# A change to a kernel

A Trainium2 kernel in raw Bass. Each change is traced through the code before it is run; then its result is given, and at the end why.

## The inputs

From the reference program:

~~~python
D_MODEL = 2048
BATCH = 1
SEQ = 256
DEPTH = 1
N_META = 16
CONV_W = D_MODEL // 2
N_CONV_GROUPS = 16
CONV_K = 3
RWKV_W = D_MODEL // 2
HEAD_N = 64
N_RWKV_HEADS = RWKV_W // HEAD_N
DECAY_LORA = 96
AAA_LORA = 96
GATE_LORA = 256
D_FF = 5632
FFN_K = 3
RMS_EPS = 1e-6
GN_EPS = 64e-5
DECAY_SCALE = math.exp(-0.5)
CONV_COLS = 3 * CONV_W
RWKV_COLS = 3 * RWKV_W + DECAY_LORA + AAA_LORA + GATE_LORA
IN_COLS = CONV_COLS + RWKV_COLS
N_MIXERS = 4
HEAD_DIM = 64
N_HEADS = D_MODEL // HEAD_DIM
N_KV_HEADS = N_HEADS // 4
GQA_GROUP = N_HEADS // N_KV_HEADS
WINDOW = 128
Q_BLOCK = 128
DIFF_HEADS = D_MODEL // (2 * HEAD_DIM)
DIFF_V_DIM = 2 * HEAD_DIM
HGRN_HEAD_DIM = 128
HGRN_HEADS = D_MODEL // HGRN_HEAD_DIM
HGRN_CHUNK = 64
IDX_HEADS = 16
IDX_DIM = 64
TOPK_MAX = 256
CONV_WIDTH = 3
NUM_BUCKETS = 32
MAX_DISTANCE = 128
N_SWA = len(range(0, DEPTH, N_MIXERS))
N_DIFF = len(range(1, DEPTH, N_MIXERS))
N_HGRN = len(range(2, DEPTH, N_MIXERS))
SWA_IN = sum(SWA_SPLITS)
def setup_inputs(seed=0):
    out = dict(first_inputs(seed))
    for name, value in second_inputs(seed + 1).items():
        if name != "x":
            out[name + "_2"] = value
    return out
def setup_inputs(seed=0):
    import zlib
    import numpy as np
    out = dict(_drawn_inputs(seed))
    spreads = {}
    factors = {'w_decay_up': 8.0, 'k_k': 7.489, 'ln_x_b': 3.223, 'swa_sinks_2': 5.346}
    for name, (base, spread) in spreads.items():
        noise = np.random.default_rng([zlib.crc32(name.encode()), seed]).standard_normal(out[name].shape)
        drawn = base * np.exp(spread * noise) if base else spread * noise
        out[name] = __import__('jax').numpy.asarray(drawn.astype(out[name].dtype))
    for name, factor in factors.items():
        out[name] = (out[name] * factor).astype(out[name].dtype)
    return out
~~~

## The kernel

This version passes the check below. Parts that the changes do not touch are left out, as marked.

~~~python
import math
from contextlib import ExitStack
import numpy as np
import concourse.bass as bass
from concourse import mybir
F32 = mybir.dt.float32
F32R = mybir.dt.float32r
ALU = mybir.AluOpType
ACT = mybir.ActivationFunctionType
P = 128
D = 2048
KT = D // P
# ... lines 13 to 22 left out
QB = 128
# ... lines 24 to 32 left out
FIRST, GROUPS, CHUNKS = {}, {}, {}
_n = 0
for _name, _g, _c in PROJECTIONS:
    FIRST[_name], GROUPS[_name], CHUNKS[_name] = _n, _g, _c
# ... lines 37 to 75 left out
N_PAIRS = 16
WEAVE = [(2, 2)] * 13 + [(1, 1)] * 3 + [(2, 0), (1, 1)]
WEAVE[12] = (2, 2)
WEAVE_FIRST = FIRST["in2"] + 24
# ... lines 80 to 100 left out
def program(nc, d):
    with ExitStack() as ctx:
# ... lines 103 to 119 left out
        ident = persistent("ident", [P, P])
# ... lines 121 to 199 left out
        vf = region("vf", [P, 4, SEQ], 72704)
        vt = region("vt", [P, 2, 512], 76800)
# ... lines 202 to 204 left out
        SINKW = 2 * (QB + 1) + QB
        sc = region("sc", [P, 2, 2, SINKW], 146432)
        pr = region("pr", [P, 2, 2, SINKW], 152608)
        pt = region("pt", [P, 2, 6, QB], 158784)
# ... lines 209 to 216 left out
        ps = ctx.enter_context(nc.psum_tensor("ps", [P, 8, 512], F32))
# ... lines 218 to 229 left out
        group_read = sem("group_read")
# ... lines 231 to 253 left out
        v_turned, vt_ready, q_first = sem("v_turned"), sem("vt_ready"), sem("q_first")
# ... lines 255 to 304 left out
        def _(sp):
            for name, groups, chunks in PROJECTIONS:
                weights = d[name]
                first = FIRST[name]
# ... lines 309 to 323 left out
        def _(pool):
# ... lines 325 to 330 left out
            for s, (name, n) in enumerate(SUMS):
# ... lines 332 to 365 left out
                if name == "in2":
# ... lines 367 to 369 left out
                    for i in range(N_PAIRS):
# ... lines 371 to 373 left out
                        pool.tensor_copy(sc[:, i % 2, :, QB:2 * QB + 130:QB + 129],
# ... lines 375 to 395 left out
        def _(act):
            def high(n, slot):
# ... lines 398 to 404 left out
                act.activation(wh[:, slot], raw[:, slot], ACT.Copy).then_inc(high_ready, 1)
            def highs(first, count, slot=0):
                if isinstance(first, int):
                    count = clamp(first, count)
                for c in range(count):
                    high(first + c, (slot + c) % RING)
# ... lines 411 to 421 left out
            def x_tile(name, k, t0, gain):
                n = TOKENS[name]
                act.activation(xh[:, k, 0:n], h[:, k, t0:t0 + n], ACT.Copy, scale=vcol(gain, k)).then_inc(x_high, 1)
                square(h[:, k, t0:t0 + n], SQ0[name] + k, n)
            def opening(name, tile):
                first = FIRST[name]
                for c in range(8):
                    tile(2 * c)
                    tile(2 * c + 1)
                    if first:
                        if c >= 2:
                            highs(first + 2 * c, 2, 2 * c % RING)
                        continue
                    if c < 3:
                        highs(1 + c, 1, 1 + c)
                    else:
                        highs(4 + c - 3, 1, (c - 3) % RING)
                if first:
                    highs(first + 16, 1)
                    take_root(name)
                    highs(first + 17, 2, 1)
                else:
                    highs(9, 3, 1)
                    take_root(name)
            def mix_group(name, g, src, n):
                if g == 3:
                    x = OUTPUTS.index(name)
                    for k in range(4):
                        if k < 3:
                            act.wait_ge(tile_done, 3 * x + k + 1)
                        else:
                            act.wait_ge(chunk_used, FIRST[name] + 4 * CHUNKS[name])
                        act.activation(sq_last[:, k, 0:n], ps[:, 4 + k, 0:n], ACT.Square).then_inc(last_sq, 1)
                    highs(kept(name), 1, kept(name) % RING)
                    return
                if name in WIDE:
                    b = 4 * (g % 2)
                    act.wait_ge(chunk_used, FIRST[name] + (g + 1) * CHUNKS[name])
                    act.activation(second[:], ps[:, b:b + 4, SEQ:2 * SEQ], ACT.Copy).then_inc(second_ready, 1)
# ... lines 461 to 463 left out
            def kept(name):
                return min(FIRST[name] + 4 * CHUNKS[name] + RING - 1, N_CHUNKS)
            def plain(name, evacuate, skipped=0, stops={}, ahead=0, late=0):
                first, per = FIRST[name], CHUNKS[name]
                for g in range(skipped, GROUPS[name]):
# ... lines 469 to 478 left out
                    highs(start, head, start % RING)
# ... lines 480 to 483 left out
                    else:
                        highs(start + head, count - head, (start + head) % RING)
# ... lines 486 to 489 left out
            def more(first, count):
                slot = first % RING
                with act.Fori(0, count // RING) as i:
                    highs(i * RING + first, RING, slot)
                highs(first + count // RING * RING, count % RING, slot)
# ... lines 495 to 497 left out
            for dst, src in ((ident, "ident"), (ones, "ones"), (bones, "bones"), (table, "table"), (onehot, "onehot"),
# ... lines 499 to 504 left out
            highs(0, 1)
# ... lines 506 to 512 left out
            highs(12, 8)
# ... lines 514 to 529 left out
            highs(20, 2)
            rates(0)
            highs(22, 3, 2)
            rates(1)
            highs(25, 3, 1)
            highs(28, 2)
            decay_rates(0)
            highs(30, 3, 2)
# ... lines 538 to 540 left out
            highs(33, 3, 1)
            highs(36, 2)
            lengths(0)
            highs(38, 3, 2)
            lengths(1)
            highs(41, 3, 1)
# ... lines 547 to 553 left out
            highs(44, 8)
            act.wait_ge(pre_dve, 3)
            decays(0)
            highs(52, 8)
            def refill(s):
                g = ENDED.get(s - 2)
                if g in (9, 12):
                    half = (g - 9) // 3
                    act.wait_ge(yv_ready, half + 1)
                    act.activation(ych[:, TILE_HALF[half]], bg[:], ACT.Copy).then_inc(y_high, 1)
                for n in USED[s]:
                    high(n + RING, n % RING)
            def squares_of_y(c):
# ... lines 567 to 569 left out
                act.activation(kn[:, :, t0:t0 + n], b[:, :, 0:n], ACT.Copy).then_inc(ysq_ready, 1)
# ... lines 571 to 575 left out
            def gates(half):
                act.wait_ge(pre_pe, 7 + half)
                act.wait_ge(bk_ready, 2 * N_RC)
                act.activation(gate[:, TILE_HALF[half]], ps[:, 0:4, 0:LG], ACT.Copy)
                for f in range(4 * half, 4 * half + 4):
                    last = act.activation(gatew[:, f], ps[:, f % 4, 0:LG], ACT.Copy, scale=vcol("ln_w", f))
                last.then_inc(pre_act, 1)
            for c in range(N_RC):
                n, t0 = CHUNK_LENGTHS[c], T0[c]
                refill(SLOT[c, "gram"])
                if c < LAST:
                    act.wait_ge(k_turned, c + 1)
                    act.activation(kt[:], bank(6), ACT.Copy).then_inc(kt_ready, 1)
                act.wait_ge(vb_turned, c + 1)
                act.activation(vb[:], bank(4), ACT.Copy).then_inc(vb_ready, 1)
                if c < LAST:
                    act.wait_ge(b_turned, c + 1)
                    act.activation(bt[:], bank(5), ACT.Copy).then_inc(bt_ready, 1)
                refill(SLOT[c, "turn"])
                for l in range(1, LEVELS[c]):
                    act.wait_ge(q_done, inner(c, l))
                    act.activation(qb[:], bank(4), ACT.Copy).then_inc(q_ready, 1)
                    if l == 1:
                        act.wait_ge(z_done, c + 1)
                        act.activation(zb[:], bank(7), ACT.Copy).then_inc(zb_ready, 1)
                    if l == 2 and c:
                        squares_of_y(c - 1)
                    if l == 3 and c:
                        spread_of_y(c - 1)
                    if l == 2 and c < LAST:
                        decays(c + 1)
                    if c == LAST and l >= 2:
                        gates(l - 2)
                    refill(SLOT[c, f"P{l}"])
                    refill(SLOT[c, f"J{l}"])
                act.wait_ge(u_done, c + 1)
                act.activation(ub[:], bank(7), ACT.Copy).then_inc(u_ready, 1)
                refill(SLOT[c, "update"])
                act.wait_ge(y_done, c + 1)
                act.activation(kn[:, :, t0:t0 + n], bank(4)[:, :, 0:n], ACT.Copy).then_inc(y_ready, 1)
                refill(SLOT[c, "output"])
                if c == LAST - 1:
                    act.wait_ge(taps_done, 2)
                    act.dma_start(gup[:], d["gup"]).then_inc(gup_landed, 16)
            act.wait_ge(yg_ready, 1)
            act.activation(yrh[:, :, 0:TA - TG], yg[:, :, 0:TA - TG], ACT.Copy).then_inc(y_high, 1)
            squares_of_y(LAST)
            refill(SLOT[LAST, "center"])
            spread_of_y(LAST)
            refill(SLOT[LAST, "var"])
            act.wait_ge(yg_ready, 2)
            act.activation(yrh[:, :, TA - TG:LG], yg[:, :, TA - TG:LG], ACT.Copy).then_inc(y_high, 1)
            act.dma_start(h[:], d["ht"]).then_inc(h_again, 16)
            plain("w_out", lambda g: mix_group("w_out", g, mix, LG), ahead=4, late=4)
            take_root("w_out")
            def residual_tile(name, k, t0, gain, base):
                act.wait_ge(h_ready, base + k + 1)
                x_tile(name, k, t0, gain)
            def feed_forward(name, block2):
                first = FIRST[name]
                P0 = PAIRS if block2 else 0
                def gated(p):
                    if not (isinstance(p, int) and p + P0 == 0):
                        act.wait_ge(av_ready, p + P0)
                    act.wait_ge(cv_ready, p + P0 + 1)
                    act.activation(sg[:], cv[:], ACT.Silu).then_inc(sg_ready, 1)
                def activated(p):
                    act.wait_ge(av_ready, p + P0 + 1)
                    act.activation(acth[:, bass.ds(p * 4, 4), :], av[:], ACT.Copy).then_inc(act_high, 1)
                def pair(p):
                    highs(p * 16 + (first + 12), 3)
                    gated(p)
                    highs(p * 16 + (first + 15), 9, 3)
                    activated(p)
                    highs(p * 16 + (first + 24), 4)
                highs(first + 19, 1, 3)
                gated(0)
                highs(first + 20, 4)
                activated(0)
                highs(first + 24, 4)
                with act.Fori(1, PAIRS) as p:
                    pair(p)
            opening("gate_up", lambda k: residual_tile("gate_up", k, TG, "g_pre_ffn", 0))
            feed_forward("gate_up", False)
            plain("down", lambda g: mix_group("down", g, mixf, SEQ), ahead=8)
            take_root("down")
            opening("in2", lambda k: residual_tile("in2", k, TU, "norm0", 16))
            act.dma_start(sinks[:], d["sinks"]).then_inc(sinks_landed, 16)
            act.wait_ge(bias_stored, 16)
# ... lines 665 to 674 stand in the diff
                act.wait_ge(sink_ready, i + 1)
                if i >= 2:
                    act.wait_ge(p_turned, i - 1)
                    act.wait_ge(sum_ready, i - 1)
                for e in range(2):
                    for b, cols in enumerate((slice(0, QB + 1), slice(QB + 1, SINKW))):
                        last = act.activation(pr[:, s, e, cols], sc[:, s, e, cols], ACT.Exp, scale=-1.0,
                                              bias=negmax[:, s, e, b:b + 1], accum_out=rowsum[:, s, e, b:b + 1])
                last.then_inc(p_ready, 1)
            def turn_out(i):
                act.wait_ge(p_turned, i + 1)
                if i >= 2:
                    act.wait_ge(o_done, i - 1)
                act.activation(pt[:, i % 2].rearrange("p t q -> p (t q)"),
                               ps[:, 6:8, :].rearrange("p b n -> p (b n)")[:, 0:6 * QB], ACT.Copy).then_inc(pt_ready, 1)
            def out_high(i):
                act.wait_ge(o_done, i + 1)
                act.activation(y2h[:, i], ps[:, 7, SEQ:2 * SEQ], ACT.Copy).then_inc(o_high, 1)
            for i in range(N_PAIRS + 2):
                if i >= 2:
                    out_high(i - 2)
                if i:
                    for n in WEAVE_USED[i - 1][1]:
                        high(n + RING, n % RING)
                if i < N_PAIRS:
                    softmax_pair(i)
                if 1 <= i <= N_PAIRS:
                    turn_out(i - 1)
                for n in WEAVE_USED[i][0]:
                    high(n + RING, n % RING)
            for n in WEAVE_USED[-1][1]:
                high(n + RING, n % RING)
            plain("out2", lambda g: mix_group("out2", g, mix2, SEQ), ahead=WOVEN_OUT)
            take_root("out2")
            opening("up2", lambda k: residual_tile("up2", k, TU, "norm2", 32))
            feed_forward("up2", True)
            plain("down2", lambda g: mix_group("down2", g, mixf, SEQ), ahead=8)
            take_root("down2")
        @block.vector
        def _(dve):
            steps = Count()
            def low(n, slot):
                dve.wait_ge(high_ready, n + 1)
                dve.tensor_tensor(wl[:, slot], raw[:, slot], wh[:, slot].bitcast(F32), ALU.subtract).then_inc(low_ready, 1)
            def lows(first, count, slot=0):
                for c in range(count):
                    low(first + c, (slot + c) % RING)
            def clamp(first, count):
                return max(0, min(count, N_CHUNKS - first))
            def more(first, count):
                slot = first % RING
                with dve.Fori(0, count // RING) as i:
                    lows(i * RING + first, RING, slot)
                lows(first + count // RING * RING, count % RING, slot)
            def inverse_root(name, dst):
                s, n = SUM[name], TOKENS[name]
                dve.wait_ge(root_ready, s + 1)
                dve.reciprocal(dst[:, 0:n], root[:, 0:n]).then_inc(rstd_ready, 1)
                dve.wait_ge(rstd_ready, s + 1)
            def x_low_tile(name, k, t0, gain):
                n = TOKENS[name]
                dve.wait_ge(x_high, 16 * XSPLIT[name] + k + 1)
                dve.scalar_tensor_tensor(xl[:, k, 0:n], h[:, k, t0:t0 + n], vcol(gain, k), xh[:, k, 0:n].bitcast(F32),
                                         ALU.mult, ALU.subtract).then_inc(x_low, 1)
            def opening(name, tile, finish):
                first = FIRST[name]
# ... lines 741 to 758 left out
            def plain(name, evacuate, skipped=0, stops={}, middles={}, ahead=0, late=0):
                first, per = FIRST[name], CHUNKS[name]
# ... lines 761 to 785 left out
            def group_full(name, g):
                ahead = {("w_out", 0): 4, ("in2", 0): 6}.get((name, g), 0)
                dve.wait_ge(chunk_used, FIRST[name] + (g + 1) * CHUNKS[name] + ahead)
# ... lines 789 to 810 left out
            def z_shift(g):
                dve.wait_ge(group_read, g + 1)
                if g:
                    dve.wait_ge(z_ready, g)
                dve.tensor_tensor(zd[:], z[:, 4 * g:4 * g + 4, 0:L], z[:, 4 * g:4 * g + 4, 1:L + 1],
                                  ALU.subtract).then_inc(dve_step, 1)
                dve.wait_ge(dve_step, steps.add())
                for k in range(4 * g, 4 * g + 4):
                    last = dve.scalar_tensor_tensor(z[:, k, 1:L + 1], zd[:, k % 4], vcol("mu", k), z[:, k, 1:L + 1],
                                                    ALU.mult, ALU.add)
                last.then_inc(z_ready, 1)
# ... lines 822 to 843 left out
            def inverse_lengths(c, half):
                n, t0 = CHUNK_LENGTHS[c], T0[c]
                part = rkr[:, TILE_HALF[half], t0:t0 + n]
                dve.wait_ge(pre_act, 9)
                dve.tensor_scalar(part, part, 1e-12, None, ALU.max).then_inc(dve_step, 1)
                dve.wait_ge(dve_step, steps.add())
                dve.reciprocal(part, part).then_inc(dve_step, 1)
                steps.add()
            def unit_keys(c):
                n, t0 = CHUNK_LENGTHS[c], T0[c]
                dve.wait_ge(dve_step, steps.n)
                dve.scalar_tensor_tensor(kn[:, :, t0:t0 + n], kn[:, :, t0:t0 + n], -1.0, rkr[:, :, t0:t0 + n], ALU.mult,
                                         ALU.mult).then_inc(dve_step, 1)
                dve.wait_ge(dve_step, steps.add())
                dve.scalar_tensor_tensor(b_[:, :, t0:t0 + n], kn[:, :, t0:t0 + n], -1.0, b_[:, :, t0:t0 + n], ALU.mult,
                                         ALU.mult).then_inc(keys_ready, 1)
            def factors(c):
                n, t0 = CHUNK_LENGTHS[c], T0[c]
                dst = fac[c % 2]
                dve.wait_ge(exp_ready, 2 * c + 2)
                dve.wait_ge(keys_ready, c + 1)
                if n < C:
                    dve.memset(dst[:, :, :, n:C], 0.0)
                dve.tensor_copy(pend[:, c], pe1[:, :, n])
                dve.tensor_tensor(dst[:, :, 0, 0:n], kn[:, :, t0:t0 + n], pe1[:, :, 0:n], ALU.mult)
                dve.tensor_tensor(dst[:, :, 1, 0:n], z[:, 12:20, 1 + t0:1 + t0 + n], pe1[:, :, 1:n + 1],
                                  ALU.mult).then_inc(fac_ready, 1)
            z_read(0)
            lows(12, 1)
            z_shift(0)
            lows(13, 7, 1)
            z_read(1)
            lows(20, 1)
            z_shift(1)
            lows(21, 7, 1)
            z_read(2)
            lows(28, 1)
            z_shift(2)
            lows(29, 2, 1)
            keys()
            lows(31, 5, 3)
            z_read(3)
            lows(36, 1)
            z_shift(3)
            lows(37, 2, 1)
            keys_by_rate()
            lows(39, 5, 3)
            z_read(4)
            lows(44, 1)
            z_shift(4)
            lows(45, 1, 1)
            inverse_lengths(0, 0)
            lows(46, 1, 2)
            inverse_lengths(0, 1)
            lows(47, 1, 3)
            unit_keys(0)
            lows(48, 1)
            decay_sums()
            lows(49, 3, 1)
            z_read(5)
            lows(52, 1)
            z_shift(5)
            lows(53, 2, 1)
# ... lines 907 to 913 stand in the diff
                if g is None:
                    return
                half, part = divmod(g - 7, 3)
                dve.wait_ge(chunk_used, 8 * (g + 1))
                if part == 2:
                    if half:
                        dve.wait_ge(y_high, half)
                        dve.wait_ge(y_low, half)
                    dve.tensor_tensor(bg[:], ps[:, 0:4, 2:LG + 2], over(rstd[:, TG:L], 4), ALU.mult).then_inc(group_read, 1)
                else:
                    if half:
                        dve.wait_ge(taps_done, half)
                    dve.tensor_tensor((hg if part else cg)[:], ps[:, 0:4, 0:LG + 2], over(rstd[:, TG - 2:L], 4),
                                      ALU.mult).then_inc(group_read, 1)
            def conv_rest(s):
                for age in range(4):
                    g = ENDED.get(s - 1 - age)
                    if g is None:
                        continue
                    half, part = divmod(g - 7, 3)
                    if part == 1 and age == 0:
                        dve.wait_ge(group_read, g + 1)
                        dve.tensor_tensor(cg[:], cg[:], hg[:], ALU.mult).then_inc(dve_step, 1)
                        conv_step[0] = steps.add()
                    elif part == 1 and age == 1:
                        dve.wait_ge(dve_step, conv_step[0])
                        for j in range(4):
                            last = dve.tensor_scalar(cc[:, j], cg[:, j, 0:LG], vcol("conv_w", 4 * half + j), None, ALU.mult)
                        last.then_inc(dve_step, 1)
                        conv_step[0] = steps.add()
                    elif part == 1:
                        tap = age - 1
                        dve.wait_ge(dve_step, conv_step[0])
                        for j in range(4):
                            last = dve.scalar_tensor_tensor(
                                cc[:, j], cg[:, j, tap:tap + LG], vcol("conv_w", RT * tap + 4 * half + j), cc[:, j],
                                ALU.mult, ALU.add)
                        if tap == 2:
                            last.then_inc(taps_done, 1)
                        else:
                            last.then_inc(dve_step, 1)
                            conv_step[0] = steps.add()
                    elif part == 2 and age == 0:
                        dve.wait_ge(taps_done, half + 1)
                        dve.wait_ge(group_read, g + 1)
                        dve.tensor_tensor(bg[:], bg[:], cc[:], ALU.mult).then_inc(yv_ready, 1)
                    elif part == 2 and age == 2:
                        dve.wait_ge(yv_ready, half + 1)
                        dve.wait_ge(y_high, half + 1)
                        dve.tensor_tensor(ycl[:, TILE_HALF[half]], bg[:], ych[:, TILE_HALF[half]].bitcast(F32),
                                          ALU.subtract).then_inc(y_low, 1)
            conv_step = [0]
            def refill(s):
                conv_rest(s)
                for n in USED.get(s - 1, []):
                    low(n + RING, n % RING)
            def level_matrix(c, l):
                if l == 2:
                    dve.wait_ge(tt_ready, level(c, 0))
                dve.tensor_tensor(am[l % 2][:], ga[:], over(lmask[:, l], RT), ALU.mult).then_inc(am_ready, 1)
            def bonus_keys(c):
                now = slice(1 + T0[c], 1 + T0[c] + CHUNK_LENGTHS[c])
                zr = z[:, 12:20, now]
                r_k = vec[:, VEC["r_k"]:VEC["r_k"] + RT].unsqueeze(2).broadcast_to([P, RT, CHUNK_LENGTHS[c]])
                dve.tensor_tensor(zr, zr, r_k, ALU.mult).then_inc(dve_step, 1)
                dve.wait_ge(dve_step, steps.add())
                dve.tensor_tensor(zr, zr, z[:, 4:12, now], ALU.mult).then_inc(bonus_keys_ready, 1)
            def bonuses(c, b):
                n, now = CHUNK_LENGTHS[c], slice(1 + T0[c], 1 + T0[c] + CHUNK_LENGTHS[c])
                dve.wait_ge(bonus_done, c + 1)
                dve.tensor_tensor(z[:, 20:28, now], z[:, 20:28, now], bank(b)[:, :, 0:n], ALU.mult).then_inc(bonus_ready, 1)
            def inverse_spread(c, half):
                part = ysq[c][:, TILE_HALF[half], 0:CHUNK_LENGTHS[c]]
                dve.wait_ge(yroot_ready, c + 1)
                dve.reciprocal(part, part).then_inc(dve_step, 1)
                steps.add()
            def unit_y(c):
                n, t0 = CHUNK_LENGTHS[c], T0[c]
                dve.wait_ge(dve_step, steps.n)
                dve.tensor_tensor(kn[:, :, t0:t0 + n], kn[:, :, t0:t0 + n], ysq[c][:, :, 0:n], ALU.mult).then_inc(yn_ready, 1)
            def gated_bonus(t0, t1, landed_bonuses):
                dve.wait_ge(pre_act, 11)
                dve.wait_ge(bonus_ready, landed_bonuses)
                for f in range(RT):
                    last = dve.scalar_tensor_tensor(z[:, 20 + f, 1 + t0:1 + t1], z[:, 20 + f, 1 + t0:1 + t1], vcol("ln_b", f),
                                                    gate[:, f, t0 - TG:t1 - TG], ALU.add, ALU.mult)
                last.then_inc(dve_step, 1)
                steps.add()
            def gated(t0, t1, units):
                out = yg[:, :, t0 - TG:t1 - TG]
                dve.wait_ge(yn_ready, units)
                dve.tensor_tensor(out, kn[:, :, t0:t1], gatew[:, :, t0 - TG:t1 - TG], ALU.mult).then_inc(dve_step, 1)
                dve.wait_ge(dve_step, steps.add())
                dve.tensor_tensor(out, out, z[:, 20:28, 1 + t0:1 + t1], ALU.add).then_inc(yg_ready, 1)
            for c in range(N_RC):
# ... lines 1009 to 1014 stand in the diff
                dve.tensor_tensor(am[0][:], grams(4)[:, :, 0], over(lmask[:, 0], RT), ALU.mult).then_inc(am_ready, 1)
                dve.tensor_copy(ga[:], grams(4)[:, :, 0]).then_inc(dve_step, 1)
                ga_step = steps.add()
# ... lines 1018 to 1023 stand in the diff
                s = SLOT[c, "turn"]
                conv_read(s)
                dve.wait_ge(am_turned, c + 1)
                dve.tensor_tensor(tn[:], bank(7), over(identc[:], RT), ALU.add).then_inc(tn_ready, 1)
                if c:
                    bonus_keys(c - 1)
                if c == LAST:
                    bonus_keys(c)
                refill(s)
                for l in range(1, LEVELS[c]):
                    s = SLOT[c, f"P{l}"]
                    conv_read(s)
                    if l + 1 < LEVELS[c]:
                        level_matrix(c, l + 1)
                    if l == 3 and c < LAST:
                        factors(c + 1)
                    if c < 2 and l in (1, 4):
                        inverse_lengths(2 * c + 1 + l // 4, 0)
                    if c < 2 and l in (2, 5):
                        unit_keys(2 * c + 1 + l // 5)
                    if c and l == 4:
                        inverse_spread(c - 1, 1)
                    if c and l == 5:
                        bonuses(c - 1, 7)
                    refill(s)
                    s = SLOT[c, f"J{l}"]
                    conv_read(s)
                    if l < LEVELS[c] - 1:
                        dve.wait_ge(dn_done, not_last(c, l))
                        dve.wait_ge(tn_ready, turned_level(c, l - 1))
                        dve.tensor_tensor(tn[:], tn[:], bank(5), ALU.add).then_inc(tn_ready, 1)
                    dve.wait_ge(dt_done, inner(c, l))
                    dve.wait_ge(tt_ready, level(c, l - 1))
                    dve.tensor_tensor(tt[:], tt[:], bank(6), ALU.add).then_inc(tt_ready, 1)
                    if c < 2 and l in (1, 4):
                        inverse_lengths(2 * c + 1 + l // 4, 1)
                    if c and l == 3:
                        inverse_spread(c - 1, 0)
                    if 0 < c < LAST and l == 4:
                        unit_y(c - 1)
                    refill(s)
                s = SLOT[c, "update"]
                conv_read(s)
                if c == LAST:
                    bonuses(c - 1, 7)
                    bonuses(c, 5)
                    inverse_spread(c - 1, 1)
                    unit_y(c - 1)
                refill(s)
                s = SLOT[c, "output"]
                conv_read(s)
                if c < LAST:
                    dve.wait_ge(s_done, c + 1)
                    ends = pend[:, c].unsqueeze(2).broadcast_to([P, RT, C])
                    if c:
                        dve.wait_ge(st_ready, c)
                        dve.tensor_tensor(st[:], st[:], bank(5), ALU.add).then_inc(dve_step, 1)
                        dve.wait_ge(dve_step, steps.add())
                    dve.tensor_tensor(st[:], st[:] if c else bank(5), ends, ALU.mult).then_inc(st_ready, 1)
                else:
                    gated_bonus(TG, TA, LAST - 1)
                    gated(TG, TA, LAST - 1)
# ... lines 1086 to 1104 left out
            def mix_out(name, dst, n):
                def evacuate(g):
                    if g == 3:
# ... lines 1108 to 1111 left out
                        kept = FIRST[name] + 4 * CHUNKS[name] + RING - 1
# ... lines 1113 to 1164 left out
            def feed_forward(name, block2):
                first = FIRST[name]
# ... lines 1167 to 1231 left out
            def evacuate_in2(g):
# ... lines 1233 to 1240 left out
                else:
                    ins = dve.tensor_tensor((vf if g else kf)[:], banks(g, 0, SEQ), r, ALU.mult)
                ins.then_inc(group_read, 1)
            evacuate_in2(0)
            lows(FIRST["in2"] + 17, 4, 1)
            evacuate_in2(1)
            lows(FIRST["in2"] + 21, 6, 1)
            def head(i, e):
                return 4 * (2 * (i // 4) + e) + i % 4
            def scores(i):
# ... lines 1251 to 1254 left out
                for e in range(2):
                    rev = bias[:, head(i, e), ::-1]
                    sink = nsinks[:, head(i, e):head(i, e) + 1]
                    dve.tensor_tensor_reduce(sc[:, s, e, 0:QB], ps[:, 4 + e, 0:QB], rev[:, QB:SEQ], -1.0, sink, ALU.add,
                                             ALU.min, negmax[:, s, e, 0:1])
                    last = dve.tensor_tensor_reduce(sc[:, s, e, QB + 1:SINKW - 1], ps[:, 4 + e, QB:384], rev, -1.0, sink,
                                                    ALU.add, ALU.min, negmax[:, s, e, 1:2])
                last.then_inc(sc_ready, 1)
            def normalise(i):
# ... lines 1264 to 1269 left out
                for e in range(2):
                    for b, cols in enumerate((slice(0, QB), slice(QB + 1, SINKW - 1))):
# ... lines 1272 to 1276 left out
            for i in range(N_PAIRS + 2):
                if i % 4 == 0 and i < N_PAIRS:
# ... lines 1279 to 1281 left out
                if i < N_PAIRS:
# ... lines 1283 to 1288 left out
                    if i == 0:
                        low(FIRST["in2"] + 27, 3)
# ... lines 1291 to 1293 left out
                if i < N_PAIRS:
# ... lines 1295 to 1312 left out
        def _(pe):
            def group(name, g, parity, moving, n, before=None):
                per = CHUNKS[name]
                chunks_of(name, g * per + FIRST[name], (FIRST[name] + parity * per) % RING, parity, moving, n,
                          range(per), before)
            def last_group(name, moving, n):
                per = CHUNKS[name]
                n0 = FIRST[name] + 3 * per
# ... lines 1321 to 1386 left out
            def open_two(name, moving, n):
                for x, (g, c) in enumerate(TWO):
                    at_chunk = FIRST[name] + x
# ... lines 1390 to 1568 left out
                finish(c, "turn")
                for l in range(1, LEVELS[c]):
                    if l == 1:
                        pe.wait_ge(vb_ready, c + 1)
                    product(c, l)
                    if l == 1:
                        terms = [(lambda f: gak[:, f], lambda f: vb[:, f])]
                        if c:
                            terms.append((lambda f: now[:, f, 0], lambda f: st[:, f]))
                        heads(7, terms, z_done)
                    finish(c, f"P{l}")
                    if l == 1 and c < LAST:
                        pe.wait_ge(kt_ready, c + 1)
                        pe.wait_ge(bt_ready, c + 1)
                    join(c, l)
                    finish(c, f"J{l}")
                pe.wait_ge(tt_ready, level(c, LEVELS[c] - 1))
                pe.wait_ge(zb_ready, c + 1)
                if c:
                    pe.wait_ge(bonus_ready, c)
                heads(7, [(lambda f: tt[:, f], lambda f: zb[:, f])], u_done)
                finish(c, "update")
                pe.wait_ge(u_ready, c + 1)
                terms = [(lambda f: vb[:, f], lambda f: grk[:, f, 0:n]), (lambda f: ub[:, f], lambda f: grb[:, f, 0:n])]
                if c:
                    terms.insert(0, (lambda f: st[:, f], lambda f: now[:, f, 1, 0:n]))
                heads(4, terms, y_done, n=n)
                if c < LAST:
                    heads(5, [(lambda f: kt[:, f], lambda f: vb[:, f]), (lambda f: bt[:, f], lambda f: ub[:, f])], s_done)
                finish(c, "output")
            centers(LAST)
            fill(SLOT[LAST, "center"])
            spreads(LAST)
            fill(SLOT[LAST, "var"])
            pe.wait_ge(yroot_ready, N_RC)
            pe.wait_ge(bonus_ready, N_RC)
            chunks_of("w_out", FIRST["w_out"] + 4, 0, 1, y_of, LG, range(0, 4))
            pe.wait_ge(y_low, 4)
            chunks_of("w_out", FIRST["w_out"] + 8, 0, 0, y_of, LG, range(4, 8))
            chunks_of("w_out", FIRST["w_out"] + 12, 0, 1, y_of, LG, range(4, 8))
            pe.wait_ge(group_read, G0["w_out"] + 1)
            group("w_out", 2, 0, y_of, LG)
            last_group("w_out", y_of, LG)
            square_sum("w_out")
            def feed_forward(name):
                n = TOKENS[name]
                r0 = G0[name]
                def x_up(k):
                    return (xh[:, k, n - SEQ:n], xl[:, k, n - SEQ:n])
                open_two(name, (x_of(n), x_up), (n, SEQ))
                with pe.Fori(1, PAIRS) as p:
                    pe.wait_ge(group_read, 2 * p + (r0 - 1))
                    group(name, 2 * p, 0, x_of(n), n)
                    pe.wait_ge(group_read, 2 * p + r0)
                    group(name, 2 * p + 1, 1, x_up, SEQ)
            def down(name, p0):
                whole(name, lambda k: (act2[:, k], None), lambda k: (act2[:, k, 0], act2[:, k, 1]), SEQ,
                      lambda k: pe.wait_ge(act_low, p0 + k // 4 + 1))
            feed_forward("gate_up")
            down("down", 0)
            open_two("in2", (x_of(SEQ), x_of(SEQ)), (SEQ, SEQ))
            def in2_piece(g, c0, c1):
# ... lines 1631 to 1644 stand in the diff
                    if kk == 0:
                        pe.wait_ge(low_ready, n + 1)
                    if x < 48:
                        g, k = 3 + x // 16, x % 16
                        if k == 0:
                            pe.wait_ge(group_read, G0["in2"] + g)
                        hi, lo = xh[:, k, 0:SEQ], xl[:, k, 0:SEQ]
                    else:
                        k = x - 48
                        if k == 0:
                            pe.wait_ge(group_read, G0["out2"])
                        pe.wait_ge(o_low, k + 1)
                    for m in range(4):
                        w_high, w_low = wh[:, n % RING, kk, m * P:(m + 1) * P], wl[:, n % RING, kk, m * P:(m + 1) * P]
                        if x >= 48:
                            pe.matmul(ps[:, m, :], w_high, yy[:, k].rearrange("p s n -> p (s n)"), start=(k == 0), stop=False)
                            last = pe.matmul(ps[:, m, 0:SEQ], w_low, yy[:, k, 0], start=False, stop=(k == KT - 1))
                            continue
                        pe.matmul(ps[:, m, 0:SEQ], w_high, hi, start=(k == 0), stop=False)
                        pe.matmul(ps[:, m, 0:SEQ], w_high, lo, start=False, stop=False)
                        last = pe.matmul(ps[:, m, 0:SEQ], w_low, hi, start=False, stop=(k == KT - 1))
                    if kk:
                        last.then_inc(chunk_used, 1)
            def scores(i):
                g2 = i // 4
                if i % 4 == 0:
                    pe.wait_ge(q_first, g2 + 1)
                if i % 4 == 1:
                    pe.wait_ge(group_read, G0["in2"] + 3 + g2)
                if i:
                    pe.wait_ge(sc_ready, i)
                for b, (q0, cols) in enumerate(((0, slice(0, QB)), (QB, slice(QB, 384)))):
                    for e in range(2):
                        rows = HEAD_ROWS[e]
                        last = pe.matmul(ps[:, 4 + e, cols], qf[rows, i, q0:q0 + QB], kf[rows, g2, 0:QB + q0], start=True, stop=True)
                last.then_inc(s_ready, 1)
            def turn(i):
                pe.wait_ge(pn_ready, i + 1)
# ... lines 1683 to 1688 stand in the diff
                        last = pe.transpose(ps[:, 6 + x // 4, QB * (x % 4):QB * (x % 4 + 1)], pr[:, i % 2, e, col:col + QB], ident[:])
                last.then_inc(p_turned, 1)
            def values(i):
                g2 = i // 4
                pe.wait_ge(pt_ready, i + 1)
                for b, terms in enumerate((((0, 0),), ((0, 1), (1, 2)))):
                    for x, (kb, t) in enumerate(terms):
                        for e in range(2):
                            last = pe.matmul(ps[HEAD_ROWS[e], 7, SEQ + QB * b:SEQ + QB * (b + 1)],
                                             vt[:, kb, P * g2 + 64 * e:P * g2 + 64 * e + 64], pt[:, i % 2, 3 * e + t, :],
                                             start=(x == 0), stop=(x == len(terms) - 1))
                last.then_inc(o_done, 1)
# ... lines 1701 to 1712 stand in the diff
            n0 = FIRST["out2"] + WOVEN_OUT
            chunks_of("out2", n0, n0 % RING, 0, lambda k: (yy[:, k], None), SEQ, range(WOVEN_OUT, 8),
                      lambda k: pe.wait_ge(o_low, k + 1))
            pe.wait_ge(o_low, N_PAIRS)
            group("out2", 1, 1, lambda k: (yy[:, k], None), SEQ)
            pe.wait_ge(group_read, G0["out2"] + 1)
            group("out2", 2, 0, lambda k: (yy[:, k], None), SEQ)
            last_group("out2", lambda k: (yy[:, k, 0], yy[:, k, 1]), SEQ)
            square_sum("out2")
            feed_forward("up2")
            down("down2", PAIRS)
def _features(v):
    return np.asarray(v).reshape(-1, P).T
def _chunks(w):
    rows, cols = w.shape
    w = w.reshape(rows // 256, 2, P, cols // 512, 512)
    return np.ascontiguousarray(w.transpose(3, 0, 2, 1, 4)).reshape(-1, P, 2, 512)
def _pad(w, axis, n):
    widths = [(0, 0)] * w.ndim
    widths[axis] = (0, n)
    return np.pad(w, widths)
def _lora_parts(v, axis):
    a, b, c = np.split(v, [LORA, 2 * LORA], axis=axis)
    return [_pad(a, axis, P - LORA), _pad(b, axis, P - LORA), c]
def _constants():
    i = np.arange(P)
    same_head = (i[:, None] // C == i[None, :] // C).astype(np.float32)
    src, dst = i[:, None] % C, i[None, :] % C
    lsrc, ldst = i[:, None] % C, np.arange(C)[None, :]
    lmask = np.stack([(lsrc // (2 * m) == ldst // (2 * m)) * (lsrc % (2 * m) < m) * (ldst % (2 * m) >= m)
                      for m in (1, 2, 4, 8, 16, 32)], axis=1)
    t = np.arange(C)[None, :]
    gmask = np.stack([(i[:, None] % C) < t, (i[:, None] % C) <= t], axis=1)
    identc = lsrc == ldst
    center = np.eye(P) - same_head / HEAD
    reset = np.ones((P, L))
    reset[:, 0:L:C] = 0.0
    dist = np.arange(384) - (QB - 1)
    ok = (dist >= 0) & (dist < QB)
    near = np.maximum(dist, 0)
    far = np.log(np.maximum(near, 1).astype(np.float32) / np.float32(16)) / np.float32(math.log(8.0))
    bucket = np.where(near < 16, near, np.minimum(16 + (far * 16).astype(np.int32), 31))
    onehot = (np.arange(32)[:, None] == bucket[None, :]) & ok[None, :]
    maskrow = np.broadcast_to(np.where(ok, 0.0, MASKED), (32, 384))
    return {"ident": np.eye(P), "ones": np.ones((P, P)), "bones": same_head, "lmask": lmask, "gmask": gmask,
            "identc": identc, "center": center, "reset": reset, "onehot": onehot, "maskrow": maskrow}
_OUT = (P, KT, SEQ)
def kernel(**inputs):
    import concourse.bacc as bacc
    from concourse.bass_utils import run_bass_kernel_spmd
    a = {k: np.asarray(v) for k, v in inputs.items()}
    hidden = np.concatenate([a["meta_tokens"], a["x"][0]], axis=0)
    conv, rwkv = a["w_in"][:, :3 * RW], a["w_in"][:, 3 * RW:]
    gate_b, gate_c, hx = np.split(conv, 3, axis=1)
    order = np.r_[RW:2 * RW, 0:RW, 2 * RW:3 * RW]
    columns = _lora_parts(rwkv[:, 3 * RW:], 1) + [rwkv[:, order]]
    for half in range(2):
        cut = slice(512 * half, 512 * half + 512)
        columns += [gate_c[:, cut], hx[:, cut], gate_b[:, cut]]
    gate, up = np.split(a["w_gate_up"], 2, axis=1)
    gate_up = np.stack([gate.reshape(D, -1, 512), up.reshape(D, -1, 512)], axis=2).reshape(D, -1)
    up2 = a["ffn_w_up_2"][0].reshape(D, 2, -1, 512).transpose(0, 2, 1, 3).reshape(D, -1)
    heads = a["swa_w_in_2"][0][:, :D].reshape(D, 4, 2, 4, HEAD).transpose(0, 1, 3, 2, 4).reshape(D, D)
# ... lines 1776 to 1805 left out
~~~

## The check

Each version is built for the chip and then run in the instruction-level simulator with its race detector on. The run must end, and the outputs must be finite and agree with the reference within bounds. A version can fail by a data race, a semaphore race, a deadlock, NaN or inf, wrong values, a read of memory that it has not written, or a refusal by the build. The simulator fills memory that was never written with NaN and refuses most reads of bytes that still belong to an earlier tile.

## Change 1, to the kernel above

~~~diff
--- before.py
+++ after.py
@@ -665,10 +665,10 @@
             act.wait_ge(x_high, 48)
             bias_src = bass.AP(scratch.tensor, 0, [[1, P], [384, N_HEADS], [1, SEQ]])
             act.dma_start(bias[:], bias_src).then_inc(bias_landed, 16)
-            highs(FIRST["in2"] + 19, 4, 3)
+            highs(FIRST["in2"] + 19, 6, 3)
             act.wait_ge(v_turned, 1)
-            act.activation(vt[:], ps[:, 4:6, :], ACT.Copy).then_inc(vt_ready, 1)
-            highs(FIRST["in2"] + 23, 5, 3)
+            act.activation(vt[:], ps[:, 6:8, :], ACT.Copy).then_inc(vt_ready, 1)
+            highs(FIRST["in2"] + 25, 3, 1)
             def softmax_pair(i):
                 s = i % 2
                 act.wait_ge(sc_ready, i + 1)
@@ -907,7 +907,6 @@
             factors(0)
             lows(55, 5, 3)
             z_read(6)
-            z_shift(6)
             dve.wait_ge(bias_stored, 16)
             def conv_read(s):
                 g = ENDED.get(s - 1)
@@ -1009,6 +1008,8 @@
                 s = SLOT[c, "gram"]
                 conv_read(s)
                 dve.wait_ge(gram_done, 2 * c + 1)
+                if c == 0:
+                    dve.wait_ge(group_read, 7)
                 dve.tensor_tensor(gak[:], grams(6)[:, :, 0], over(gmask[:, 0], RT), ALU.mult)
                 dve.tensor_tensor(grk[:], grams(6)[:, :, 1], over(gmask[:, 1], RT), ALU.mult).then_inc(k_masked, 1)
                 dve.wait_ge(gram_done, 2 * c + 2)
@@ -1018,6 +1019,8 @@
                 dve.tensor_tensor(grb[:], grams(4)[:, :, 1], over(gmask[:, 1], RT), ALU.mult).then_inc(b_masked, 1)
                 dve.wait_ge(am_ready, level(c, 0))
                 dve.tensor_tensor(tt[:], am[0][:], over(identc[:], RT), ALU.add).then_inc(tt_ready, 1)
+                if c == 0:
+                    z_shift(6)
                 dve.wait_ge(dve_step, ga_step)
                 level_matrix(c, 1)
                 refill(s)
@@ -1631,14 +1634,12 @@
                 n0 = FIRST["in2"] + 8 * g + c0
                 chunks_of("in2", n0, n0 % RING, 0, x_of(SEQ), SEQ, range(c0, c1))
             pe.wait_ge(group_read, G0["in2"] + 1)
-            in2_piece(2, 0, 4)
+            in2_piece(2, 0, 8)
             pe.wait_ge(group_read, G0["in2"] + 2)
             for kb in range(2):
                 for g2 in range(4):
-                    last = pe.transpose(ps[:, 4 + kb, P * g2:P * (g2 + 1)], vf[:, g2, QB * kb:QB * (kb + 1)], ident[:])
+                    last = pe.transpose(ps[:, 6 + kb, P * g2:P * (g2 + 1)], vf[:, g2, QB * kb:QB * (kb + 1)], ident[:])
             last.then_inc(v_turned, 1)
-            in2_piece(2, 4, 8)
-            pe.wait_ge(vt_ready, 1)
             def fill_attention(part):
                 for x in part:
                     n, kk = WEAVE_FIRST + x // 2, x % 2
@@ -1683,6 +1684,8 @@
                 if i:
                     pe.wait_ge(pt_ready, i)
                     pe.wait_ge(o_low, i)
+                else:
+                    pe.wait_ge(vt_ready, 1)
                 for e in range(2):
                     for t, col in enumerate((0, QB + 1, 2 * QB + 1)):
                         x = 3 * e + t
@@ -1701,12 +1704,16 @@
             for i in range(N_PAIRS + 2):
                 if i == N_PAIRS + 1:
                     fill_attention(WEAVE_FILL[i][0])
-                if i >= 2:
+                if 2 <= i < 13:
                     values(i - 2)
                 if i < N_PAIRS:
                     scores(i)
+                if 13 <= i < N_PAIRS:
+                    values(i - 2)
                 if i <= N_PAIRS:
                     fill_attention(WEAVE_FILL[i][0])
+                if i >= N_PAIRS:
+                    values(i - 2)
                 if 1 <= i <= N_PAIRS:
                     turn(i - 1)
                 fill_attention(WEAVE_FILL[i][1])
~~~

### Trace

1. Hunks in order.
   - ACT `in2`: `highs(+19, 6, 3)`, the vt copy from banks 6:8 instead of 4:6, then `highs(+25, 3, 1)`.
   - DVE setup: `z_shift(6)` removed after `z_read(6)`.
   - DVE recurrence, c == 0: new wait `group_read` 7 before the write of `gak`.
   - DVE, c == 0: `z_shift(6)` placed after the write of `tt`; it touches `zd`, z tiles 24..27, `dve_step`, `z_ready`.
   - PE `in2`: group 2 runs as chunks 0..7 at once, then the transposes of vf go to banks 6, 7; the `vt_ready` wait is removed there.
   - PE `turn`: `vt_ready` awaited when i == 0.
   - PE attention loop: `values(i - 2)` goes before scores for i < 13, after scores for 13..15, after the first fill for 16 and 17.

2. Ring slots. `highs(25, 3, 1)` and `highs(33, 3, 1)` against `highs(20, 2)` and `highs(28, 2)` fit a ring of 4. Chunk +19 is slot 3, six chunks take slots 3,0,1,2,3,0, and +25 is slot 1. The ACT sequence is still 19..27 without a gap, nine chunks as before (4+5, now 6+3). This closes.

3. Can ACT and PE block each other around `v_turned`? PE runs chunks 16..23 before the transposes. ACT issues highs through 24 before `act.wait_ge(v_turned, 1)`, so chunk 23 has its high. With a ring of 4, high 24 reuses chunk 20's slot, which PE uses before the transposes. On DVE, `lows(+17, 4, 1)` covers 17..20, then `evacuate_in2(1)`, then lows 21..26. Lows 21..24 need only highs already issued; low 25 waits for a high that follows the vt copy, but PE needs chunk 25 only in the weave. With the old `highs(+19, 4, 3)`, chunk 23 would have hung; the larger count is what closes it.

4. Are banks 6, 7 free for the transposes? `evacuate_in2(1)` reads `banks(g, 0, SEQ)` for group 1, the 4..7 half, and `pe.wait_ge(group_read, G0["in2"] + 2)` still precedes the transposes. Group 2 has parity 0, so its eight chunks stay in banks 0..3, guarded by `G0["in2"] + 1`. Any earlier root read by ACT for `in2` feeds rstd, which `evacuate_in2` needs, so `group_read` covers it too. Each kb fills 4 x 128 = 512 fp32 columns, exactly one bank. The ACT source [P,2,512] matches `vt`.

5. Removing the wait before `scores(0)`: scores write banks 4, 5. ACT now reads 6, 7, so those are different banks; the Trainium skill's PSUM page makes the collision a matter of bank and quadrant. Banks 4, 5 were last read by group 1's evacuation, already awaited. First writer of banks 6, 7 after the copy: `turn(0)` at i = 1, behind the new `pe.wait_ge(vt_ready, 1)`. `values(0)` runs at i = 2, later in PE's program and after that same wait, so the read of `vt` is ordered as well. The fill at i = 0 writes banks 0..3 only.

6. Does `turn(0)` waiting on `vt_ready` make a cycle? The copy needs only `v_turned`, which PE raised before the loop. ACT does highs 25..27 after it; those wait for chunks 21..23, all used in the one piece. No cycle.

7. Attention loop, bank 7. `turn(j)` waits `o_low` j, so before `values(i-2)` at trip i, `turn(i-2)` at trip i-1 had already waited for output i-3 to be read. `values` also waits `pt_ready` i-1, so ACT's copy of banks 6, 7 is over. Trip 13: scores(13), values(11), fill, turn(12). `turn(12)` needs `o_low` 12, given by values(11) just before it. Trip 16: fill, values(14), turn(15), which needs `o_low` 15. Trip 17: fill, values(15). Each is in the required order.

8. Does `scores(i)` before `values(i-2)` stall? `scores(i)` waits `sc_ready` i, from DVE's scores of pair i-1; ACT's `out_high(i-3)` and the softmax of i-1 rest on values(i-3), done at PE trip i-1. Trip 13's scores also wait `G0["in2"] + 6`, the same value `G0["out2"]` that trip 12's fill already waits for, since `in2` has groups 3..5 woven after three.

9. Does a fill placed before `values` wait for something that `values` releases? WEAVE sums to 52 + 6 + 2 + 2 = 62 half chunks. Trips 0..12 cover x 0..51; trips 13, 14, 15 cover 52..57; trip 16 covers 58, 59; trip 17 covers 60, 61. At 16, k = 10, 11 needs `o_low` 12, from values(11) at trip 13. Chunk index 29 needs ACT's high, issued once chunk 25 is used at trip 12's second part, so in ACT trip 13, ahead of `out_high(14)`. Trips 13..15 need `o_low` up to 10, likewise earlier. At 17 the fill already came first before the change. DVE's woven lows are left out; the margin of three trips suggests no cycle.

10. `z_shift(6)` itself. It waits `group_read` 7 and `z_ready` 6, both DVE's own earlier increments, so it cannot wait on PE. The `dve_step` count is made in code order: `ga_step` is taken before, `z_shift` adds one and waits for it, and the later `wait_ge(dve_step, ga_step)` is already satisfied. `zd` rewritten after the `z_ready` 6 wait is ordered against the preceding shift.

11. Who needs z tiles 24..27? Columns are packed as 4 tiles of lora, then k 4..11, r 12..19, v 20..27. `factors(0)` reads z 12..19 only, finished by `z_shift(4)`. The v tiles feed the v transposes and the bonuses. The v transpose goes to bank 4 (`vb` copies `bank(4)`), which the B grams occupy until `b_masked`; DVE raises `b_masked` before reaching `z_shift(6)`, so a PE wait on `z_ready` 7 placed at that transpose is satisfiable. If PE waited for 7 before the grams it would hang; if it relied on `b_masked` alone it would race. Those PE lines are left out and settle neither case. The bonuses run from c = 1, after the PE chain.

12. New wait before `gak`: `z_read(6)` is no longer followed by a `group_read` wait from `z_shift(6)`, and the VectorE page says the DRAIN that follows every DVE op does not make a same-engine read-after-write safe. The added `dve.wait_ge(group_read, 7)` restores that ordering for whatever `z_read(6)` reads or writes. At that point the value 7 can come only from DVE's in-order increments. Whether `zd` shares bytes with `gak`, `ga`, `tt` or `am` depends on region lines that are left out; the printed lines show no such overlap.

13. Weighing: banks, ring order and the weave all close. The riskiest new access is the late write of z 24..27 against PE's v transpose, closed from the printed side by `last.then_inc(z_ready, 1)` and by the shift's independence of PE; the unseen PE wait and the unseen placement of `zd` keep a residue of doubt, split between a hang and a race. A pass is forecast.

Verdict before the run: it passes the check (chance of passing: 72 in 100).

### Result

The version passed the check.

## Why change 1 passed

A near version deadlocked:

~~~text
DeadlockException: Deadlock detected!
simulate(): machine quiescent with 59 timeline(s) still parked — deadlock:
  core 0 I-15044: parked on SemWait { wait: SyncWait { sync_type: semaphore, id: 105, ant_name: Some("low_ready"), wait_mode: sem_ge_imm, wait_value: Some(424), wait_reg: None }, receive_overhead_ns: 29 }
  core 0 I-15
~~~

From that version to this one:

~~~diff
--- before.py
+++ after.py
@@ -666,8 +666,8 @@
             bias_src = bass.AP(scratch.tensor, 0, [[1, P], [384, N_HEADS], [1, SEQ]])
             act.dma_start(bias[:], bias_src).then_inc(bias_landed, 16)
-            highs(FIRST["in2"] + 19, 4, 3)
+            highs(FIRST["in2"] + 19, 6, 3)
             act.wait_ge(v_turned, 1)
             act.activation(vt[:], ps[:, 6:8, :], ACT.Copy).then_inc(vt_ready, 1)
-            highs(FIRST["in2"] + 23, 5, 3)
+            highs(FIRST["in2"] + 25, 3, 1)
             def softmax_pair(i):
                 s = i % 2
~~~

The riskiest place is the pass through `in2` group 2. PE now runs `in2_piece(2, 0, 8)`, chunks +16 to +23, before the transposes that raise `v_turned`. Every chunk needs its low, and `low(n, slot)` waits `high_ready` n + 1 from ACT. So ACT must issue the high of +23 before `act.wait_ge(v_turned, 1)`. The line `highs(FIRST["in2"] + 19, 6, 3)` does so: it covers +19 to +24. +24 needs only +20's slot, which PE frees inside the same piece.

The near version had `highs(FIRST["in2"] + 19, 4, 3)`, which ends at +22. ACT then waits for `v_turned`, PE for the low of +23, and DVE for the high of +23, which stands behind ACT's wait. The message names `low_ready` 424. With n + 1 = 424 that is chunk 423, which is `FIRST["in2"]` + 23 if `FIRST["in2"]` is 400. Its definition is left out, but the column widths give 104 + 32 + 176 + 88 = 400. The message is cut off, so the other two sides of the cycle are likely, read from the code.

The rule comes from the code: each engine's stream is in order, so a high that PE needs before `v_turned` cannot stand after ACT's wait for it. The chip was not run.

The trace in hindsight. The forecast was right. Step 3 decided it: it ran chunks 16..23 against highs through 24 and said that with four highs "chunk 23 would have hung", which is the near version's deadlock on `low_ready` 424. Recounted, nine highs (6+3), slots 3,0,1,2,3,0 and 62 half chunks all hold. 

Steps 11 and 12 rested on left-out lines: PE's wait before the v transpose, and where `zd` lies against `gak`, `ga`, `tt` and `am`. Step 9 left DVE's woven lows to a three-trip margin, also unseen. The pass settles these doubts for the simulated run, but does not show which left-out line protects them.

To carry over. When matmul chunks are moved ahead of a step whose semaphore the chunk-preparing engine awaits, count the last chunk now needed before that step and check that its preparation is issued before the wait, with ring slots that free themselves in time.
